# A change to a kernel

A Trainium2 kernel in raw Bass. Each change is traced through the code before it is run; then its result is given, and at the end why.

## The inputs

From the reference program:

~~~python
D_MODEL = 1024
BATCH = 1
SEQ = 512
DEPTH = 1
HEAD_DIM = 64
FOX_HEADS = 8
SB_HEADS = 4
POOL_GROUPS = 4
POOL_WINDOWS = (2, 4, 8, 16)
POOL_GROUP_DIM = 64
FOX_W = FOX_HEADS * HEAD_DIM
SB_W = SB_HEADS * HEAD_DIM
POOL_W = POOL_GROUPS * POOL_GROUP_DIM
D_MIX = FOX_W + POOL_W + SB_W
Q_BLOCK = 128
EPS = 1e-6
NEG = -1e30
IN_SPLITS = (
    FOX_W, FOX_W, FOX_W, FOX_W,
    FOX_HEADS,
    POOL_W, POOL_W,
    SB_W, SB_W, SB_W, SB_W,
)
D_IN = sum(IN_SPLITS)
DEPTH_2 = 2
N_A_LAYERS = DEPTH_2 // 2
N_B_LAYERS = DEPTH_2 - N_A_LAYERS
M_HEADS = 4
M_DV = D_MODEL // M_HEADS
M_DK = M_DV // 2
M_CHUNK = 64
GATE_CAP = 15.0
M_QK_W = M_HEADS * M_DK
M_V_W = M_HEADS * M_DV
M_IN_COLS = 2 * M_QK_W + 2 * M_V_W + 2 * M_HEADS
M_SPLITS = [M_QK_W, 2 * M_QK_W, 2 * M_QK_W + M_V_W, 2 * M_QK_W + 2 * M_V_W, 2 * M_QK_W + 2 * M_V_W + M_HEADS]
A_HEAD_DIM = 64
A_Q_HEADS = D_MODEL // A_HEAD_DIM
A_KV_HEADS = 4
A_GROUP = A_Q_HEADS // A_KV_HEADS
WINDOW = 128
PLE_DIM = 256
def setup_inputs(seed=0):
    out = dict(first_inputs(seed))
    for name, value in second_inputs(seed + 1).items():
        if name != "x":
            out[name + "_2"] = value
    return out
def setup_inputs(seed=0):
    import zlib
    import numpy as np
    out = dict(_drawn_inputs(seed))
    spreads = {}
    factors = {'norm_g': 4.388,
     'q_norm_g': 31.036,
     'k_norm_g': 26.308,
     'pool_scale': 22.882,
     'a_b_igate_2': 200.0,
     'a_head_norm_g_2': 200.0,
     'kv_b_2': 8.0,
     'b_b_q_2': 47.857,
     'b_sinks_2': 8.0,
     'b_b_o_2': 4.247,
     'ple_b_gate_2': 8.0,
     'a_b_fgate_2': 8.0}
    for name, (base, spread) in spreads.items():
        noise = np.random.default_rng([zlib.crc32(name.encode()), seed]).standard_normal(out[name].shape)
        drawn = base * np.exp(spread * noise) if base else spread * noise
        out[name] = __import__('jax').numpy.asarray(drawn.astype(out[name].dtype))
    for name, factor in factors.items():
        out[name] = (out[name] * factor).astype(out[name].dtype)
    return out
~~~

## The kernel

This version passes the check below. Parts that the changes do not touch are left out, as marked.

~~~python
from contextlib import ExitStack
import numpy as np
import concourse.bass as bass
from concourse import mybir
F32 = mybir.dt.float32
F32R = mybir.dt.float32r
I32 = mybir.dt.int32
BF16 = mybir.dt.bfloat16
ACT = mybir.ActivationFunctionType
ALU = mybir.AluOpType
P = 128
T = 512
NT = T // P
D = 1024
KD = D // P
# ... lines 16 to 19 left out
M_HEADS, M_DK, M_DV = 4, 128, 256
# ... lines 21 to 28 left out
RAW_SLOTS, W_SLOTS = 2, 4
X_PARTS = 4
WOVEN = 3
ACC = 4
PACKED_AT = {0: 0, 1: T, 3: T + 3 * P, 2: 2 * T}
# ... lines 34 to 45 left out
        self.first, self.tiles, self.per_tile, self.reader = first, tiles, per_tile, reader
        self.blocks = int(tiles * per_tile)
        self.last = first + self.blocks
        self.act_before, self.dve_before = act_before, dve_before
        self.before = act_before if reader == "act" else dve_before
# ... lines 51 to 59 left out
def constant_columns():
# ... lines 61 to 90 left out
    at, cols = {}, []
    for name, a in parts.items():
        a = np.asarray(a, np.float32)
        at[name] = (sum(x.shape[1] for x in cols), a.shape[1])
        cols.append(a)
    return at, np.ascontiguousarray(np.concatenate(cols, 1))
CONST_AT, CONSTANTS = constant_columns()
# ... lines 98 to 102 left out
PARAM_AT = {}
# ... lines 104 to 123 left out
def build(nc, x, weights, constants, params, positions, ple_in, out):
    with ExitStack() as ctx:
        def sb(name, shape, dt=F32, where=ctx):
            return where.enter_context(nc.sbuf_tensor(name, shape, dt))
        def sem(name):
            return ctx.enter_context(nc.semaphore(name))
        X = sb("X", [P, KD, T])
        A_hi = sb("A_hi", [P, KD, T], F32R)
        A_lo = sb("A_lo", [P, KD, T], F32R)
        W_raw = sb("W_raw", [P, RAW_SLOTS, KD * P])
        W_hi = sb("W_hi", [P, W_SLOTS, KD * P], F32R)
        W_lo = sb("W_lo", [P, W_SLOTS, KD * P], F32R)
        CONST = sb("CONST", [P, CONSTANTS.shape[1]])
# ... lines 137 to 143 stand in the diff
        GK = sb("GK", [P, 1])
        EPS_COL = sb("EPS_COL", [P, 2])
        HOLD, HOLD_ACT = sb("HOLD", [1, 1 + W_SLOTS]), sb("HOLD_ACT", [1, 20])
        IDENT_B, FOX_MASK_B = sb("IDENT_B", [P, P], BF16), sb("FOX_MASK_B", [P, P], BF16)
        BEFORE_B, PAST_B = sb("BEFORE_B", [P, P], BF16), sb("PAST_B", [P, P], BF16)
        BAND_MASK_B, ONE_B = sb("BAND_MASK_B", [P, 2 * P], BF16), sb("ONE_B", [3, P], BF16)
        with ExitStack() as part:
            QK = sb("QK", [P, 8, T], F32, part)
            SBQ, SBK = sb("SBQ", [P, SB_HEADS, T], F32, part), sb("SBK", [P, 2, T], F32, part)
# ... lines 153 to 171 left out
            with ExitStack() as sub:
                ATT = sb("ATT", [P, 2, PACKED], F32, sub)
                SP_T = sb("SP_T", [P, 2, PACKED], F32, sub)
        with ExitStack() as part:
            MQK = sb("MQK", [P, 8, T], F32, part)
# ... lines 177 to 182 left out
            with ExitStack() as sub:
                MG = sb("MG", [36, 3, T], F32, sub)
                ROWS = sb("ROWS", [M_HEADS, 4, T], F32, sub)
# ... lines 186 to 202 left out
        PS = ctx.enter_context(nc.psum_tensor("PS", [P, 8, T], F32))
        def const(name, width=None, row=slice(None), skip=0):
            at, full = CONST_AT[name]
            return CONST[row, at + skip:at + skip + (width or full)]
        def param(name, i=0, rows=slice(None)):
            at = PARAM_AT[name][0]
            return PARAM[rows, at + i:at + i + 1]
        x_in = [sem(f"x_in{part}") for part in range(X_PARTS)]
        c_in, c_rest, p_in, pos_in, ple_got, out_done = (sem(n) for n in (
            "c_in", "c_rest", "p_in", "pos_in", "ple_got", "out_done"))
# ... lines 213 to 215 left out
        sums_read = {"act": sem("sums_read_act"), "dve": sem("sums_read_dve")}
        by_act, by_dve = sums_read["act"], sums_read["dve"]
        a_hi, a_lo = sem("a_hi"), sem("a_lo")
        h_sq, h_hi, h_lo = sem("h_sq"), sem("h_hi"), sem("h_lo")
        p_hi, p_lo = sem("p_hi"), sem("p_lo")
# ... lines 221 to 227 stand in the diff
        v_ready = sem("v_ready")
        zeroed, hold_set = sem("zeroed"), sem("hold_set")
        stage_zeroed = sem("stage_zeroed")
        mix_ready = sem("mix_ready")
        gated = sem("gated")
# ... lines 233 to 243 left out
        m_spread, m_dec, m_scored, m_w, m_weighed, m_den_read, m_var, m_sd, m_normed, m_turned = (
            sem("m_" + n) for n in ("spread", "dec", "scored", "w", "weighed", "den_read", "var", "sd", "normed", "turned"))
# ... lines 246 to 266 left out
        def sink_at(p, h):
            at = PARAM_AT["sinks"][0]
# ... lines 269 to 275 left out
        def packed(buffer, slot, j=None, skip=0, width=None):
            if j is None:
                return buffer[:, slot, :]
            at = PACKED_AT[j] + skip
# ... lines 280 to 288 left out
        class Own:
# ... lines 290 to 295 left out
            def wait(self):
                n = self.n
                if self.loop is not None:
                    n = self.start + (self.n - self.start) + self.loop * self.per
                self.eng.wait_ge(self.s, n)
# ... lines 301 to 326 left out
        def _(pool):
            def split(n, s, use):
                r = s % RAW_SLOTS
                pool.wait_ge(w_in[r], 16 * (use + 1))
                if not early(n, W_SLOTS):
                    pool.wait_ge(block_done, n - W_SLOTS + 1)
                pool.tensor_tensor(HOLD[:, 1 + s:2 + s], HOLD[:, 0:1], HOLD[:, 0:1], ALU.add)
                pool.tensor_scalar(W_hi[:, s, :], W_raw[:, r, :], 1.0, 1.0, ALU.mult, ALU.mult).then_inc(w_hi, 1)
                pool.wait_ge(w_hi, n + 1)
                pool.tensor_tensor(W_lo[:, s, :], W_raw[:, r, :], W_hi[:, s, :].bitcast(F32),
                                   ALU.subtract).then_inc(w_lo, 1)
            pool.memset(HOLD[:], 0.0).then_inc(hold_set, 1)
            pool.wait_ge(hold_set, 1)
            uses = W_SLOTS // RAW_SLOTS
            for n in range(W_SLOTS):
                split(n, n, n // RAW_SLOTS)
            with pool.Fori(1, N_BLOCKS // W_SLOTS) as g:
                for s in range(W_SLOTS):
                    split(g * W_SLOTS + s, s, g * uses + s // RAW_SLOTS)
            for n in range(N_BLOCKS // W_SLOTS * W_SLOTS, N_BLOCKS):
                split(n, n % W_SLOTS, n // RAW_SLOTS)
        @block.tensor
        def _(pe):
            def product(phase, hi, lo, ready, ready_at, beside=None, woven=False,
                        between=None):
                ph = PLAN[phase]
                per = max(1, int(ph.per_tile))
                pe.wait_ge(by_act, ph.act_before)
                if ph.dve_before:
# ... lines 356 to 362 stand in the diff
                            if k == 0:
# ... lines 364 to 369 stand in the diff
                        if between and k == 0:
                            between()
                def tile(i, j):
                    if woven and early(i, WOVEN):
# ... lines 374 to 378 left out
                    bank = j % ACC
                    if not early(i, ACC):
                        pe.wait_ge(sums_read[ph.reader], ph.before + i - ACC + 1)
                    for b in range(per):
                        slot = (ph.first + j * per + b) % W_SLOTS
                        pe.wait_ge(w_lo, i * per + (ph.first + b + 1))
                        for k in range(KD):
                            kk = b * KD + k
                            if early(i, 1):
                                pe.wait_ge(ready, ready_at + kk + 1)
                            w = slice(k * P, k * P + P)
                            first, last = kk == 0, kk == per * KD - 1
                            pe.matmul(PS[:, bank, :], W_hi[:, slot, w], hi[:, kk, :], start=first, stop=False)
                            pe.matmul(PS[:, bank, :], W_lo[:, slot, w], hi[:, kk, :], start=False, stop=False)
                            done = pe.matmul(PS[:, bank, :], W_hi[:, slot, w], lo[:, kk, :], start=False, stop=last)
# ... lines 394 to 396 left out
                grouped(pe, ph.tiles, tile, ACC)
# ... lines 398 to 401 left out
            def turn_values(phase, at):
                ph = PLAN[phase]
                def turn(i):
                    pe.wait_ge(by_act, ph.before + i + 1)
                    if i >= 2:
                        pe.wait_ge(v_ready, at + i - 1)
                    for t in range(NT):
                        mm = pe.transpose(PS[:, beside_bank(i), t * P:t * P + P], SQ[:, i % 2, t * P:t * P + P],
                                          const("ident"))
                    mm.then_inc(turned, 1)
                return turn
# ... lines 413 to 430 stand in the diff
                    pe.wait_ge(c_rest, 16)
                pe.wait_ge(qk_sq, i + 1)
                if i >= 2:
                    pe.wait_ge(qk_sd, i - 1)
                pe.matmul(PS[:, beside_bank(i), :], const("head_mean"), SQ[:, i % 2, :], start=True,
                          stop=True).then_inc(qk_ms, 1)
            def softmax_attention(S, keys, stage, values, mask, log_gates=None):
                PR_, PT_, O_, Q_ = stage
                def turn_outputs(p):
                    pe.wait_ge(S.o_read, p * 2 + 2)
                    for t in range(NT):
                        mm = pe.transpose(PS[:, 2, t * P:t * P + P], O_[:, t, :], const("ident"))
                    mm.then_inc(S.pair_turned, 1)
                def pair(p, k_tile, next_k=None, first=False, last=None):
                    def u(n):
                        return p * 8 + n
                    def scores(pair_, n, k_tile):
                        h, i = n // NT, n % NT
                        first, width = keys(i)
                        bank = 3 + n % 3
# ... lines 451 to 460 left out
                        mm = pe.matmul(PS[:, bank, width - mw:width], IDENT_B[:], mask[:, mask.shape[1] - mw:], start=False,
                                       stop=True)
                        mm.then_inc(S.scored, 1)
                    def transposes(n):
                        first, width = keys(n % NT)
# ... lines 466 to 468 left out
                        for j in range(width // P):
                            mm = pe.transpose(PS[:, 6 + n % 2, j * P:j * P + P], PR_[:, n % 2, j * P:j * P + P],
                                              const("ident"))
                        mm.then_inc(S.turned, 1)
                    def weigh(n):
# ... lines 474 to 478 left out
                        for j in range(width // P):
                            mm = pe.matmul(PS[:, h, i * P:i * P + P], PT_[:, n % 2, j * P:j * P + P],
# ... lines 481 to 500 left out
            def pool_product():
                for c in range(2):
                    pe.wait_ge(pooled, c + 1)
                    at = PARAM_AT["w_pool"][0] + c * P
                    pe.matmul(PS[:, 6 + c, :], PARAM[:, at:at + P], POOLED[:, c, :], start=True,
                              stop=True).then_inc(pool_done, 1)
            def stick_scores(h):
# ... lines 508 to 511 left out
                for j in range(NT):
                    mm = pe.matmul(packed_scores(h, j), SBK[:, h // 2, j * P:j * P + P], SBQ[:, h, j * P:T],
                                   start=j != 3, stop=True, skip_group_check=True)
                mm.then_inc(sb_scored, 1)
            def stick_breaking():
                def sums(h, tiles=range(NT)):
                    pe.wait_ge(sb_sp, NT * (h + 1))
                    for j in tiles:
# ... lines 520 to 524 left out
                        mm = pe.matmul(packed_scores(h, j)[:, 0:P], IDENT_B[:], BEFORE_B[:], start=False, stop=True,
# ... lines 526 to 528 left out
                def gate(i):
                    ph = PLAN["late1"]
                    slot = (ph.first + i) % W_SLOTS
# ... lines 532 to 540 left out
                def weigh(h):
                    c, half = h // 2, slice(h % 2 * HD, h % 2 * HD + HD)
                    pe.wait_ge(sb_att, h + 1)
                    for j in range(NT):
                        mm = pe.matmul(PS[half, 6 + c, j * P:T], V1[:, j, 4 + c, half], packed(ATT, h % 2, j),
# ... lines 546 to 564 left out
            def memory_columns():
                pe.wait_ge(v_ready, 14)
                pe.wait_ge(m_rows, 1)
                for t in range(NT):
                    for r in range(2):
                        mm = pe.transpose(PS[:, 6, (t * 2 + r) * M_HEADS:(t * 2 + r + 1) * M_HEADS],
                                          ROWS[:, r * 3, t * P:t * P + P], const("ident", M_HEADS, slice(0, M_HEADS)))
                mm.then_inc(m_cols_turned, 1)
            def spread_maxima(h):
# ... lines 574 to 578 left out
                for bank in (plain, plain + 1):
                    mm = pe.matmul(PS[:, bank, :], const("select", P, slice(0, M_HEADS), h * P), ROWS[:, 2, :],
                                   start=True, stop=True)
                for t in range(NT):
                    mm = pe.matmul(PS[:, plain + 1, t * P:t * P + P], IDENT_B[:], PAST_B[:], start=False,
                                   stop=True, skip_group_check=True)
                mm.then_inc(m_spread, 1)
            def matrix_memory():
                def scores(h):
                    if h:
                        pe.wait_ge(m_w, h)
                    for j in range(NT):
                        mm = pe.matmul(packed_scores(1, j), MQK[:, 2 * h + 1, j * P:j * P + P], MQK[:, 2 * h, j * P:T],
                                       start=j != 3, stop=True, skip_group_check=True)
                    mm.then_inc(m_scored, 1)
                def weigh(h):
# ... lines 595 to 599 left out
                    for i in range(NT):
                        for j in range(i + 1):
                            weights = packed(DEC, h, j, (i - j) * P, P)
                            pe.matmul(memory_out(h, i), weights, V2[:, j, h, 0:M_DV], start=j == 0, stop=j == i)
                            mm = pe.matmul(PS[:, 3, i:i + 1], weights, V2[:, j, h, M_DV:M_DV + 1], start=j == 0,
                                           stop=j == i)
                    mm.then_inc(m_weighed, 1)
# ... lines 607 to 613 left out
            def turn_memory(f):
                h, c = f // 2, f % 2
                pe.wait_ge(m_normed, NT * (3 if f in (3, 4) else h + 1))
                if f == 5:
                    pe.wait_ge(m_den_read, M_HEADS)
                for t in range(NT):
# ... lines 620 to 632 stand in the diff
                product(phase, A_hi, A_lo, a_lo, KD * A_STAGE[stage], beside=beside, woven=woven,
                        between=between)
            def project(l, i):
                ph = PLAN[f"proj{l}"]
                n, quarter = ph.first + i // 4, i % 4
                if i == 0:
# ... lines 639 to 645 stand in the diff
                    slot = n % W_SLOTS
                    pe.matmul(PS[:, i % ACC, :], W_hi[:, slot, w], P_hi[:, k, :], start=k == 0, stop=False)
                    pe.matmul(PS[:, i % ACC, :], W_lo[:, slot, w], P_hi[:, k, :], start=False, stop=False)
                    mm = pe.matmul(PS[:, i % ACC, :], W_hi[:, slot, w], P_lo[:, k, :], start=False, stop=k == 1)
                mm.then_inc(block_done if quarter == 3 else proj_part, 1)
            def mlp(l):
# ... lines 652 to 659 stand in the diff
                ph = PLAN["rope3"]
                pe.wait_ge(by_act, ph.before + i + 1)
                if i >= 2:
                    pe.wait_ge(roped, i - 1)
                pe.matmul(PS[:, beside_bank(i), :], const("rope"), RAWQ[:, i % 2, :], start=True,
# ... lines 665 to 722 left out
        def _(act):
            own = Own(act, act_own)
            held, tables = [0], [8]
            def sums(phase, step):
                ph = PLAN[phase]
                def tile(i, j):
                    act.wait_ge(block_done, (i + 1) * int(ph.per_tile) + ph.first)
                    step(i, PS[:, j % ACC, :], ph.before + i)
                grouped(act, ph.tiles, tile, ACC)
            def split(source, k, stage, ready, at):
                act.wait_ge(ready, at)
                act.activation(A_hi[:, k, :], source, ACT.Copy).then_inc(a_hi, 1)
            def hold():
                at = held[0] = held[0] % 8 + 1
                act.activation(HOLD_ACT[:, at:at + 1], HOLD_ACT[:, 0:1], ACT.Copy)
            def load_table(func):
                at = tables[0] = tables[0] + 1
                act.activation(HOLD_ACT[:, at:at + 1], HOLD_ACT[:, 0:1], func)
            def log_one_plus_exp(dst, src):
                own(act.activation(dst, src, ACT.Abs))
                own.wait()
                own(act.activation(dst, dst, ACT.Exp, scale=-1.0))
                own.wait()
                return act.activation(dst, dst, ACT.Ln, bias=1.0)
# ... lines 747 to 751 left out
            def first_norm():
                act.wait_ge(zeroed, 1)
                load_table(ACT.Sqrt)
                for k in range(KD):
                    if k % (KD // X_PARTS) == 0:
                        act.wait_ge(x_in[k // (KD // X_PARTS)], 16)
                    if k >= 2:
# ... lines 759 to 765 stand in the diff
                act.activation(FF[:, 0, :], bank[0:FOX_HEADS], ACT.Identity, bias=param("b_f", 0, slice(0, FOX_HEADS))).then_inc(by_act, 1)
                act.wait_ge(by_act, at + 1)
                log_one_plus_exp(FF[:, 1, :], FF[:, 0, :]).then_inc(fox_soft, 1)
            def head_sd(i):
                act.wait_ge(qk_ms, i + 1)
                if i >= 2:
                    act.wait_ge(qk_normed, i - 1)
                act.activation(MIX[:, i % 2, :], PS[:, 4 + i % 2, :], ACT.Sqrt, bias=EPS_COL[:, 0:1]).then_inc(qk_sd, 1)
            def fox_qk(i, bank, at):
                act.activation(QK[:, i, :], bank, ACT.Copy).then_inc(by_act, 1)
                act.wait_ge(by_act, at + 1)
                if i >= 2:
                    act.wait_ge(qk_ms, i - 1)
                act.activation(SQ[:, i % 2, :], QK[:, i, :], ACT.Square).then_inc(qk_sq, 1)
                if i:
                    head_sd(i - 1)
            def sb_pool(i, bank, at):
                if i < 2:
                    act.activation(SBQ[0:HD, 2 * i, :], bank[0:HD], ACT.Copy, scale=QK_SCALE)
                    act.activation(SBQ[HD:P, 2 * i + 1, :], bank[HD:P], ACT.Copy, scale=QK_SCALE).then_inc(by_act, 1)
                elif i < 4:
                    act.activation(SBK[:, i - 2, :], bank, ACT.Copy).then_inc(by_act, 1)
                else:
                    act.activation(PX[:, i - 4, PAD:], bank, ACT.Copy).then_inc(by_act, 1)
            def values(at_v, bias=False):
                def step(i, bank, at):
                    if i >= 2:
                        act.wait_ge(turned, at_v + i - 1)
                    if bias:
                        act.activation(SQ[:, i % 2, :], bank, ACT.Identity, bias=param("b_v", i)).then_inc(by_act, 1)
                    else:
                        act.activation(SQ[:, i % 2, :], bank, ACT.Copy).then_inc(by_act, 1)
# ... lines 798 to 803 left out
            def softmax_attention(S, keys, stage, mixed_at=None, sinks=False):
                PR_, PT_, Q_ = stage
# ... lines 806 to 886 left out
            def memory_gates(i, bank, at):
                act.activation(MG[:, 0, :], bank[0:36], ACT.Identity, bias=param("b_gates", 0, slice(0, 36))).then_inc(by_act, 1)
                act.wait_ge(by_act, at + 1)
                act.activation(MG[:, 1, :], MG[:, 0, :], ACT.Tanh, scale=1.0 / CAP).then_inc(m_tanh, 1)
# ... lines 891 to 895 left out
            def memory_columns():
# ... lines 897 to 899 left out
                act.activation(MCOL[:, :, 1, :], cols[:, :, 1, :], ACT.Exp, scale=-1.0).then_inc(m_cols, 1)
                act.wait_ge(m_cols, 1)
            def decays():
                for h in range(M_HEADS):
                    act.wait_ge(m_spread, h + 1)
                    plain = spread_bank(h)
                    for j in range(NT):
                        u = MCOL[:, j, 0, h:h + 1]
                        if j + 1 < NT:
                            act.activation(packed(DEC, h, j, P), PS[:, plain, (j + 1) * P:T], ACT.Exp, bias=u)
                        last = act.activation(packed(DEC, h, j, 0, P), PS[:, plain + 1, j * P:j * P + P], ACT.Exp, bias=u)
                    last.then_inc(m_dec, 1)
            def matrix_memory():
                load_table(ACT.Sqrt)
                for h in range(M_HEADS):
                    act.wait_ge(m_var, h + 1)
                    act.activation(SMALL[:, 12 + 4 * h:16 + 4 * h], SMALL[:, 12 + 4 * h:16 + 4 * h], ACT.Sqrt,
                                   bias=EPS_COL[:, 1:2]).then_inc(m_sd, 1)
                for f in range(KD):
                    split(MIX[:, f % 2, :], f, 3, mix_ready, 16 + f + 1)
            def squares(phase, n):
                ph = PLAN[phase]
# ... lines 922 to 938 stand in the diff
                    base = HALF_FF * (2 * l + half)
                    def hidden(i, bank, at):
                        slot = (i if isinstance(i, int) else at_j[0]) % 2
                        if not early(i, 2):
                            act.wait_ge(h_sq, i + (base - 1))
                        act.activation(RELU[:, slot, :], bank, ACT.Relu).then_inc(by_act, 1)
                        act.wait_ge(h_sq, i + (base + 1))
                        hold()
                        act.activation(H_hi[:, i, :], SQR[:, slot, :], ACT.Copy).then_inc(h_hi, 1)
                    ph = PLAN[f"up{l}{letter}"]
                    at_j = [0]
                    def tile(i, j):
                        at_j[0] = j
                        act.wait_ge(block_done, i + (ph.first + 1))
                        hidden(i, PS[:, j, :], None)
                    grouped(act, ph.tiles, tile, ACC)
# ... lines 955 to 960 left out
            def embed(l):
                ph = PLAN[f"proj{l}"]
                def projected(i):
                    if i % 4 == 3:
                        act.wait_ge(block_done, ph.first + i // 4 + 1)
                    else:
                        act.wait_ge(proj_part, 6 * l + i // 4 * 3 + i % 4 + 1)
                    act.activation(PROJ[:, i, :], PS[:, i % ACC, :], ACT.Copy).then_inc(by_act, 1)
# ... lines 969 to 1040 left out
        def _(dve):
# ... lines 1042 to 1045 left out
            def prepare():
# ... lines 1047 to 1052 left out
                dve.memset(EPS_COL[:, 0:1], EPS).then_inc(zeroed, 1)
                dve.wait_ge(zeroed, 1)
            def angles():
# ... lines 1056 to 1061 left out
                own.wait()
                own(dve.tensor_scalar(TURN[:], ANG[:], 1.0 / two_pi, magic, ALU.mult, ALU.add))
                own.wait()
                own(dve.tensor_scalar(TURN[:], TURN[:], magic, None, ALU.subtract))
                own.wait()
                for c in (c1, c2, c3):
                    own(dve.scalar_tensor_tensor(out=ANG[:], in0=TURN[:], scalar=-c, in1=ANG[:], op0=ALU.mult, op1=ALU.add))
                    own.wait()
                top = float(np.nextafter(np.float32(np.pi), np.float32(0)))
                own(dve.tensor_scalar(ANG[:], ANG[:], top, -top, ALU.min, ALU.max))
                own.wait()
                own(dve.tensor_scalar(ROT_TMP[:], ANG[:], float(np.pi / 2), -two_pi, ALU.is_gt, ALU.mult))
                own.wait()
                dve.scalar_tensor_tensor(out=TURN[:], in0=ANG[:], scalar=float(np.pi / 2), in1=ROT_TMP[:], op0=ALU.add,
                                         op1=ALU.add).then_inc(angle_ready, 1)
                dve.wait_ge(angle_ready, 1)
                dve.tensor_scalar(TURN[:], TURN[:], top, -top, ALU.min, ALU.max).then_inc(angle_ready, 1)
            def add_square(i, n_before):
                dve.wait_ge(sq_ready, n_before + i + 1)
                if i:
                    dve.wait_ge(sq_added, n_before + i)
                dve.tensor_tensor(SQSUM[:], SQSUM[:], SQ[:, i % 2, :], ALU.add).then_inc(sq_added, 1)
# ... lines 1084 to 1104 stand in the diff
                    dve.scalar_tensor_tensor(out=MIX[:, k % 2, :], in0=X[:, k, :], scalar=param("norm_g", k), in1=PS[:, 6, :],
                                             op0=ALU.mult, op1=ALU.mult).then_inc(mix_ready, 1)
                    if k:
                        low_part(k - 1, 0, MIX[:, (k - 1) % 2, :])
                low_part(KD - 1, 0, MIX[:, (KD - 1) % 2, :])
            def running_sum(out, rows_in):
                n = out.shape[0]
                return dve.tensor_tensor_scan(out, MEAN[0:n, :], rows_in, 0.0, ALU.mult, ALU.add)
            def fox_gates():
                dve.wait_ge(fox_soft, 1)
                own(dve.scalar_tensor_tensor(out=FF[:, 2, :], in0=FF[:, 0, :], scalar=0.0, in1=FF[:, 1, :], op0=ALU.min,
                                             op1=ALU.subtract))
                own.wait()
                own(running_sum(FF[:, 1, :], FF[:, 2, :]))
                own.wait()
                own(dve.tensor_scalar(FF[:, 0, :], FF[:, 1, :], -1.0, None, ALU.mult))
                own.wait()
                for part in range(3):
                    dve.tensor_copy(FF_PART[:, part, :], FF[:, 0, :]).then_inc(fox_rows, 1)
                    if part < 2:
                        dve.wait_ge(fox_rows, part + 1)
                        own(dve.tensor_tensor(FF[:, 0, :], FF[:, 0, :], FF_PART[:, part, :], ALU.subtract))
                        own.wait()
            def fox_qk():
                for i in range(8):
                    dve.wait_ge(qk_sd, i + 1)
                    own(dve.reciprocal(MIX[:, i % 2, :], MIX[:, i % 2, :]))
                    own.wait()
                    g = GK[:, 0:1] if i < 4 else param("k_norm_g")
                    dve.scalar_tensor_tensor(out=QK[:, i, :], in0=QK[:, i, :], scalar=g, in1=MIX[:, i % 2, :],
                                             op0=ALU.mult, op1=ALU.mult).then_inc(qk_normed, 1)
# ... lines 1136 to 1220 left out
            def stick_breaking():
                def softplus(h):
# ... lines 1223 to 1225 left out
                    dve.scalar_tensor_tensor(out=packed(SP_T, h % 2), in0=packed_scores(h), scalar=0.0, in1=packed(ATT, h % 2),
                                             op0=ALU.max, op1=ALU.add).then_inc(sb_sp1, 1)
                    dve.wait_ge(sb_sp1, h + 1)
                    for j in range(NT):
                        diagonal = packed(SP_T, h % 2, j)[:, 0:P]
                        dve.tensor_tensor(diagonal, diagonal, const("before_mul"), ALU.mult).then_inc(sb_sp, 1)
                def low(k):
                    low_part(k, KD, mixed1(k))
                def mix(c):
                    dve.wait_ge(sb_weighed, 2 * c + 2)
                    dve.wait_ge(late_gates, 1)
                    dve.tensor_tensor(mixed1(6 + c), PS[:, 6 + c, :], G1[:, 6 + c, :], ALU.mult).then_inc(mix_ready, 1)
                softplus(0)
                softplus(1)
                for c in range(2):
                    dve.tensor_tensor(mixed1(4 + c), PX[:, c, PAD:], G1[:, 4 + c, :], ALU.mult).then_inc(mix_ready, 1)
# ... lines 1242 to 1244 left out
                    low(k)
                for c in range(2):
                    mix(c)
                    if c:
                        low(6)
# ... lines 1250 to 1260 stand in the diff
                    dve.wait_ge(block_done, ph.first + (i + 1) * ph.per_tile)
                    if scale and not bias:
                        dve.scalar_tensor_tensor(out=X[:, i, :], in0=X[:, i, :], scalar=scale, in1=PS[:, i % ACC, :],
# ... lines 1264 to 1293 stand in the diff
                    dve.wait_ge(centred, KD * n + k + 1)
                    dve.tensor_tensor(X[:, k, :], X[:, k, :], PS[:, 6, :], ALU.mult).then_inc(normed, 1)
# ... lines 1296 to 1302 stand in the diff
                    base, ph = HALF_FF * (2 * l + half), PLAN[f"up{l}{letter}"]
                    def tile(i, j):
                        slot = j % 2
                        dve.wait_ge(by_act, i + (ph.before + 1))
                        if not early(i, 2):
                            dve.wait_ge(h_lo, i + (base - 1))
                        dve.tensor_tensor(SQR[:, slot, :], RELU[:, slot, :], RELU[:, slot, :], ALU.mult).then_inc(h_sq, 1)
                        dve.wait_ge(h_hi, i + (base + 1))
                        dve.tensor_tensor(H_lo[:, i, :], SQR[:, slot, :], H_hi[:, i, :].bitcast(F32),
                                          ALU.subtract).then_inc(h_lo, 1)
                    grouped(dve, ph.tiles, tile, ACC)
                    if half == 1:
                        dve.wait_ge(p_hi, l + 1)
                        dve.tensor_tensor(P_lo[:], RELU[:], P_hi[:].bitcast(F32), ALU.subtract).then_inc(p_lo, 1)
# ... lines 1317 to 1320 left out
            def embed(l):
                ph = PLAN[f"gate{l}"]
                for i in range(KD):
                    dve.wait_ge(by_act, ph.before + i + 1)
                    dve.tensor_tensor(GATE[:, i, :], GATE[:, i, :], PROJ[:, i, :], ALU.mult).then_inc(gated, 1)
                    dve.wait_ge(gated, KD * l + i + 1)
                    dve.tensor_tensor(X[:, i, :], X[:, i, :], GATE[:, i, :], ALU.add).then_inc(embedded, 1)
# ... lines 1328 to 1348 left out
            def matrix_memory():
# ... lines 1350 to 1354 left out
                def small(name, h, i=None):
                    at = {"sd": 12, "r": 28}[name] + NT * h
                    return SMALL[:, at:at + NT] if i is None else SMALL[:, at + i:at + i + 1]
                den = SMALL[:, 44:48]
                def statistics(h):
                    r, var = small("r", h), small("sd", h)
# ... lines 1361 to 1425 left out
            dve.tensor_copy(IDENT_B[:], const("ident"))
# ... lines 1427 to 1430 left out
            dve.tensor_copy(ONE_B[:], const("one", P, slice(0, 3)))
# ... lines 1432 to 1512 left out
    def col(v, at=0):
# ... lines 1514 to 1559 left out
~~~

## The check

Each version is built for the chip and then run in the instruction-level simulator with its race detector on. The run must end, and the outputs must be finite and agree with the reference within bounds. A version can fail by a data race, a semaphore race, a deadlock, NaN or inf, wrong values, a read of memory that it has not written, or a refusal by the build. The simulator fills memory that was never written with NaN and refuses most reads of bytes that still belong to an earlier tile. The race detector takes semaphore waits and drains, with what follows from them, as order. Queue order serves between TensorE's matmuls and transposes, except in the row-tile case below; on another engine it does not order a compute instruction's write after an earlier compute instruction's read, whatever the distance. It also counts as data races, when nothing orders them, two engines on one PSUM bank and 32-partition quadrant, reads included; two matmuls from different row tiles of one tiling mode into one bank and quadrant; and two Pool instructions in which different Q7 cores both read or both write the same 16 partitions, the cores being counted from each operand's start partition. A wait on an engine's compute instruction covers its earlier compute instructions. Most reads of SBUF or PSUM bytes last written under another tensor's name are refused, padding included.

## Change 1, to the kernel above

~~~diff
--- before.py
+++ after.py
@@ -137,7 +137,7 @@
         PARAM = sb("PARAM", [P, N_PARAMS])
         SUM, SQSUM = sb("SUM", [P, T]), sb("SQSUM", [P, T])
         SQ = sb("SQ", [P, 2, T])
-        MEAN, RSTD = sb("MEAN", [P, T]), sb("RSTD", [P, T])
+        MEAN = sb("MEAN", [P, T])
         COS, SIN = sb("COS", [P, T]), sb("SIN", [P, T])
         MIX = sb("MIX", [P, 2, T])
         SMALL = sb("SMALL", [P, 64])
@@ -221,7 +221,8 @@
         sq_ready, sum_added, sq_added = sem("sq_ready"), sem("sum_added"), sem("sq_added")
         stats_done, mean_ready = sem("stats_done"), sem("mean_ready")
         var_ready, sd_ready = sem("var_ready"), sem("sd_ready")
-        diag_ready, rstd_ready = sem("diag_ready"), sem("rstd_ready")
+        rstd_cols, rstd_ready = sem("rstd_cols"), sem("rstd_ready")
+        mean_cols = sem("mean_cols")
         centred, normed, x_ready = sem("centred"), sem("normed"), sem("x_ready")
         act_own, dve_own = sem("act_own"), sem("dve_own")
         turned = sem("turned")
@@ -356,7 +357,7 @@
                     pe.wait_ge(by_dve, ph.dve_before)
                 def weave():
                     for k in range(KD):
-                        pe.wait_ge(ready, ready_at + k + 1)
+                        pe.wait_ge(a_hi, ready_at + k + 1)
                         w = slice(k * P, k * P + P)
                         for i in range(WOVEN):
                             slot = (ph.first + i) % W_SLOTS
@@ -364,6 +365,9 @@
                                 pe.wait_ge(w_lo, ph.first + i + 1)
                             pe.matmul(PS[:, i, :], W_hi[:, slot, w], hi[:, k, :], start=k == 0, stop=False)
                             pe.matmul(PS[:, i, :], W_lo[:, slot, w], hi[:, k, :], start=False, stop=False)
+                        pe.wait_ge(a_lo, ready_at + k + 1)
+                        for i in range(WOVEN):
+                            slot = (ph.first + i) % W_SLOTS
                             done = pe.matmul(PS[:, i, :], W_hi[:, slot, w], lo[:, k, :], start=False, stop=k == KD - 1)
                             if k == KD - 1:
                                 done.then_inc(block_done, 1)
@@ -413,18 +417,21 @@
             def angles():
                 pe.wait_ge(pos_float, 1)
                 pe.matmul(PS[:, 6, :], const("one", row=slice(0, 1)), POS_F[:], start=True, stop=True).then_inc(pos_wide, 1)
-            def norm_columns(source, at):
+            def norm_columns(source, bank):
                 for t in range(NT):
-                    mm = pe.matmul(PS[:, 5, at + t:at + t + 1], source[:, t * P:t * P + P], const("mean", 1), start=True,
+                    mm = pe.matmul(PS[:, bank, t:t + 1], source[:, t * P:t * P + P], const("mean", 1), start=True,
                                    stop=True)
                 return mm
             def spread_rstd(n):
-                pe.wait_ge(diag_ready, NT * (n + 1))
-                pe.matmul(PS[:, 6, :], const("one"), RSTD[:], start=True, stop=True).then_inc(rstd_ready, 1)
+                pe.wait_ge(rstd_cols, n + 1)
+                for t in range(NT):
+                    mm = pe.matmul(PS[:, 6, t * P:t * P + P], SMALL[:, 48 + t:49 + t].broadcast_to([P, P]), const("ident"),
+                                   start=True, stop=True)
+                mm.then_inc(rstd_ready, 1)
             def first_norm():
                 pe.wait_ge(c_in, 16)
                 pe.wait_ge(sq_added, KD)
-                norm_columns(SQSUM, NT).then_inc(stats_done, 1)
+                norm_columns(SQSUM, 5).then_inc(stats_done, 1)
                 spread_rstd(0)
             def head_norm(i):
                 if i == 0:
@@ -620,13 +627,13 @@
                     mm = pe.transpose(PS[:, TURNED_BANK[f], t * P:t * P + P], H2F[:, h, t, c * P:c * P + P],
                                       const("ident"))
                 mm.then_inc(m_turned, 1)
-            def layer_stats(n, behind_sums=lambda: None, behind_rstd=lambda: None):
-                pe.wait_ge(sum_added, KD * (n + 1))
+            def layer_stats(n, before_sums=lambda: None, behind_rstd=lambda: None):
+                before_sums()
+                pe.wait_ge(sum_added, (KD - 1) * (n + 1))
+                norm_columns(SUM, 7).then_inc(mean_cols, 1)
+                pe.wait_ge(sq_added, KD + (KD - 1) * (n + 1))
+                norm_columns(SQSUM, 5).then_inc(stats_done, 1)
                 pe.matmul(PS[:, 4, :], const("mean"), SUM[:], start=True, stop=True).then_inc(mean_ready, 1)
-                norm_columns(SUM, 0)
-                pe.wait_ge(sq_added, KD * (n + 2))
-                norm_columns(SQSUM, NT).then_inc(stats_done, 1)
-                behind_sums()
                 spread_rstd(n + 1)
                 behind_rstd()
             def from_a(phase, stage, beside=None, woven=False, between=None):
@@ -639,7 +646,9 @@
                     pe.wait_ge(p_lo, l + 1)
                 if quarter == 0:
                     pe.wait_ge(w_lo, n + 1)
-                if i >= ACC:
+                if i < ACC:
+                    pe.wait_ge(by_dve, ph.dve_before - ACC + i + 1)
+                else:
                     pe.wait_ge(by_act, ph.before + i - ACC + 1)
                 for k in range(2):
                     w = slice((quarter * 2 + k) * P, (quarter * 2 + k + 1) * P)
@@ -652,8 +661,7 @@
                 for half, letter in enumerate("ab"):
                     from_a(f"up{l}{letter}", f"ln{2 * l}", woven=half == 0)
                     product(f"down{l}{letter}", H_hi, H_lo, h_lo, HALF_FF * (2 * l + half))
-                layer_stats(2 * l + 1, lambda: [project(l, i) for i in (0, 1)],
-                            lambda: [project(l, i) for i in range(2, KD)])
+                layer_stats(2 * l + 1, lambda: project(l, 0), lambda: [project(l, i) for i in range(1, KD)])
             def embed(l):
                 from_a(f"gate{l}", f"ln{2 * l + 1}", woven=True)
             def rope_swap(i):
@@ -759,7 +767,7 @@
                         act.wait_ge(sq_added, k - 1)
                     act.activation(SQ[:, k % 2, :], X[:, k, :], ACT.Square).then_inc(sq_ready, 1)
                 act.wait_ge(stats_done, 1)
-                act.activation(SMALL[:, 48:52], PS[:, 5, NT:2 * NT], ACT.Sqrt, bias=EPS_COL[:, 0:1]).then_inc(sd_ready, 1)
+                act.activation(SMALL[:, 48:52], PS[:, 5, 0:NT], ACT.Sqrt, bias=EPS_COL[:, 0:1]).then_inc(sd_ready, 1)
                 for k in range(KD):
                     split(MIX[:, k % 2, :], k, 0, mix_ready, k + 1)
             def fox_gates(i, bank, at):
@@ -922,17 +930,17 @@
                 load_table(ACT.Sqrt)
                 for i in range(KD):
                     act.wait_ge(by_dve, ph.before + i + 1)
-                    if i >= 2:
-                        act.wait_ge(sq_added, KD * (n + 1) + i - 1)
-                    act.activation(SQ[:, i % 2, :], X[:, i, :], ACT.Square).then_inc(sq_ready, 1)
+                    if i >= 3:
+                        act.wait_ge(sq_added, KD + (KD - 1) * n + i - 2)
+                    act.activation(SQ[:, i % 2, :] if i else PS[:, 6, :], X[:, i, :], ACT.Square).then_inc(sq_ready, 1)
             def layer_norm(n, g, b, stage, between=lambda k: None):
                 act.wait_ge(var_ready, n + 1)
                 act.activation(SMALL[:, 48:52], SMALL[:, 56:60], ACT.Sqrt, bias=EPS_COL[:, 1:2]).then_inc(sd_ready, 1)
                 between(0)
                 for k in range(KD):
                     act.wait_ge(normed, KD * n + k + 1)
+                    act.activation(A_hi[:, k, :], X[:, k, :], ACT.Identity, scale=param(g, k), bias=param(b, k)).then_inc(a_hi, 1)
                     act.activation(X[:, k, :], X[:, k, :], ACT.Identity, scale=param(g, k), bias=param(b, k)).then_inc(x_ready, 1)
-                    split(X[:, k, :], k, stage, x_ready, KD * n + k + 1)
                     between(k + 1)
             def mlp(l):
                 for half, letter in enumerate("ab"):
@@ -1084,21 +1092,16 @@
             def mix_slot(k, stage_at):
                 if k >= 2:
                     dve.wait_ge(a_lo, stage_at + k - 1)
-            def diagonals(n):
+            def reciprocal_columns(n):
                 rstd = SMALL[:, 48:52]
                 dve.wait_ge(sd_ready, n + 1)
-                own(dve.reciprocal(rstd, rstd))
-                own.wait()
-                for t in range(NT):
-                    dve.tensor_scalar(RSTD[:, t * P:t * P + P], const("ident"), SMALL[:, 48 + t:49 + t], None,
-                                      ALU.mult).then_inc(diag_ready, 1)
+                dve.reciprocal(rstd, rstd).then_inc(rstd_cols, 1)
             def first_norm():
                 for k in range(KD):
                     add_square(k, 0)
                 dve.wait_ge(p_in, 16)
                 own(dve.tensor_scalar(GK[:, 0:1], param("q_norm_g"), QK_SCALE, None, ALU.mult))
-                dve.wait_ge(c_in, 16)
-                diagonals(0)
+                reciprocal_columns(0)
                 dve.wait_ge(rstd_ready, 1)
                 for k in range(KD):
                     mix_slot(k, 0)
@@ -1250,11 +1253,16 @@
                 low(7)
             def residual(phase, n=None, scale=None, bias=None):
                 ph = PLAN[phase]
-                if n is not None:
-                    own(dve.memset(SUM[:], 0.0))
-                    own(dve.memset(SQSUM[:], 0.0))
-                    own.wait()
+                def add_square_to(i):
+                    if i:
+                        dve.wait_ge(sq_ready, KD * (n + 1) + i + 1)
+                        if i > 1:
+                            dve.wait_ge(sq_added, KD + (KD - 1) * n + i - 1)
+                        out = PS[:, 6, :] if i + 1 < KD else SQSUM[:]
+                        dve.tensor_tensor(out, PS[:, 6, :], SQ[:, i % 2, :], ALU.add).then_inc(sq_added, 1)
                 for i in range(KD):
+                    if n is not None and i:
+                        add_square_to(i - 1)
                     if bias:
                         own(dve.tensor_scalar(X[:, i, :], X[:, i, :], scale, param(bias, i), ALU.mult, ALU.add))
                         own.wait()
@@ -1264,30 +1272,31 @@
                                                  op0=ALU.mult, op1=ALU.add).then_inc(by_dve, 1)
                     else:
                         dve.tensor_tensor(X[:, i, :], X[:, i, :], PS[:, i % ACC, :], ALU.add).then_inc(by_dve, 1)
-                    if n is not None:
+                    if n is not None and i:
                         dve.wait_ge(by_dve, ph.before + i + 1)
-                        if i:
-                            dve.wait_ge(sum_added, KD * n + i)
-                        dve.tensor_tensor(SUM[:], SUM[:], X[:, i, :], ALU.add).then_inc(sum_added, 1)
-                        if i:
-                            add_square(i - 1, KD * (n + 1))
+                        if i > 1:
+                            dve.wait_ge(sum_added, (KD - 1) * n + i - 1)
+                        out = PS[:, 7, :] if i + 1 < KD else SUM[:]
+                        dve.tensor_tensor(out, PS[:, 7, :] if i > 1 else X[:, 0, :], X[:, i, :],
+                                          ALU.add).then_inc(sum_added, 1)
                 if n is not None:
-                    add_square(KD - 1, KD * (n + 1))
+                    add_square_to(KD - 1)
             def layer_norm(n, stage_at):
                 mean, square, var = SMALL[:, 48:52], SMALL[:, 52:56], SMALL[:, 56:60]
                 def centre(k):
                     dve.tensor_tensor(X[:, k, :], X[:, k, :], PS[:, 4, :], ALU.subtract).then_inc(centred, 1)
-                dve.wait_ge(stats_done, n + 2)
-                own(dve.tensor_copy(mean, PS[:, 5, 0:NT]))
+                dve.wait_ge(mean_cols, n + 1)
+                own(dve.tensor_copy(mean, PS[:, 7, 0:NT]))
                 own.wait()
                 own(dve.tensor_tensor(square, mean, mean, ALU.mult))
                 own.wait()
-                own(dve.tensor_tensor(var, PS[:, 5, NT:2 * NT], square, ALU.subtract))
+                dve.wait_ge(stats_done, n + 2)
+                own(dve.tensor_tensor(var, PS[:, 5, 0:NT], square, ALU.subtract))
                 own.wait()
                 dve.tensor_scalar(var, var, 0.0, None, ALU.max).then_inc(var_ready, 1)
+                reciprocal_columns(n + 1)
                 dve.wait_ge(mean_ready, n + 1)
                 centre(0)
-                diagonals(n + 1)
                 centre(1)
                 dve.wait_ge(rstd_ready, n + 2)
                 for k in range(KD):
@@ -1296,7 +1305,9 @@
                     if k + 2 < KD:
                         centre(k + 2)
                     if k:
+                        dve.wait_ge(x_ready, KD * n + k)
                         low_part(k - 1, stage_at, X[:, k - 1, :])
+                dve.wait_ge(x_ready, KD * (n + 1))
                 low_part(KD - 1, stage_at, X[:, KD - 1, :])
             def mlp(l):
                 for half, letter in enumerate("ab"):
~~~

### Trace

1. The diff, hunk by hunk.
   - RSTD [P, T] is dropped, so SBUF shrinks.
   - Semaphore `diag_ready` goes; `rstd_cols` and `mean_cols` appear.
   - `weave` waits `a_hi` before the two hi products, then `a_lo` before the lo product.
   - `norm_columns` takes a bank and writes columns 0..3. `spread_rstd` becomes four broadcast matmuls into bank 6.
   - `layer_stats` has new counts, mean columns in bank 7, and `before_sums` first.
   - `project` waits `by_dve` for i < 4. `mlp` runs `project(l, 0)` early and 1..7 late.
   - ACT `first_norm` reads PS[5, 0:NT].
   - ACT `squares` puts tile 0 in PS[6]. ACT `layer_norm` writes A_hi straight from X, then X in place.
   - DVE: `diagonals` becomes `reciprocal_columns`, and a `c_in` wait goes. `residual` accumulates in PS[7] and PS[6], with seven increments per layer. `layer_norm` is reordered, and low parts wait `x_ready`.

2. `weave`. At k = 0, PE waits `a_hi >= ready_at+1`, issues W_hi·hi with start=True and W_lo·hi on banks 0, 1, 2, then waits `a_lo >= ready_at+1` for the lo products. At k = 7 the third product carries stop and increments `block_done`. Both semaphores step once per k, so `ready_at` serves both. Each bank holds one open group. This hunk closes.

3. `spread_rstd`. out[m, q] = sum over p of SMALL[p, 48+t]·ident[p, q] = rstd of token q in tile t, which is what the diagonal gave. The weights are fp32 in SBUF with free step 0. The four start=True matmuls clear bank 6's bits, but nothing accumulates, so the data stays. The wait `rstd_cols >= n+1` matches one increment per norm. DVE next writes SMALL[48:52] in the following norm, after it has waited on `rstd_ready`, so PE's reads are over.

4. Removed `dve.wait_ge(c_in, 16)`. Is DVE's later `tensor_copy(IDENT_B[:], const("ident"))` still ordered? If it runs after `first_norm`, `rstd_ready >= 1` comes from PE behind its own `c_in` wait. If it runs before, this wait never covered it. Its position is left out, but both cases leave the removal harmless.

5. Sum chain. At i = 1, DVE adds X0 and X1 into PS[7]. At i = 2 it waits `sum_added >= 7n+1` and adds X2. At i = 7 it waits 7n+6 and writes SUM. PE waits 7(n+1), then writes bank 7 columns, so DVE's bank 7 accesses are complete. DVE reads them after `mean_cols >= n+1`. Each add has one PSUM input, and its output is fp32. The old SUM was read by PE before `mean_ready`, on which DVE waited.

6. Square chain. ACT tile 0 waits for the first residual `by_dve`, which covers DVE's earlier reads of bank 6. DVE at i = 1 waits `sq_ready >= 8(n+1)+2`, which covers PS[6] and SQ slot 1. At i = 2 it waits `sq_added >= 8+7n+1`; at i = 7 it waits 8+7n+6 and writes SQSUM. ACT at i = 3 reuses slot 1 after `sq_added >= 8+7n+1`, which is exactly the add of square 1. At i = 7 it waits 8+7n+5, the add of square 5. PE waits 8+7(n+1). All counts agree.

7. `project(l, 0)`. It waits `by_dve >= dve_before-3`, which is five tiles of the eight in the last residual, provided `dve_before` counts that phase. Tile 4 is bank 0's last, and tiles 5..7 are in banks 1..3. For i = 3 the wait is all eight. Could ACT's `between(0)` deadlock, since it may evacuate projections? `sd_ready` is issued before it; that frees DVE's reciprocal, then PE's spread, then project 1. There is no cycle.

8. DVE `layer_norm`. `mean_cols`, then the own waits, `stats_done >= n+2`, and `var_ready`; ACT takes Sqrt and increments `sd_ready`; the reciprocal waits `sd_ready >= n+2`. PE's mean matmul waits on nothing of these. Low part k-1 waits `x_ready >= 8n+k`, that is k results of this norm. The last waits 8(n+1). These match.

9. ACT `layer_norm`. At k = 0 it waits `normed >= 8n+1`, then runs:
   `act.activation(A_hi[:, k, :], X[:, k, :], ACT.Identity, ...).then_inc(a_hi, 1)`
   `act.activation(X[:, k, :], X[:, k, :], ACT.Identity, ...).then_inc(x_ready, 1)`.
   The first reads X[:, 0, :], 128 partitions by 512 fp32. The second writes those same bytes. Does anything order that write after the first's read? No wait stands between them: `between(k + 1)` comes after both, and `normed` was awaited before both. The first increments `a_hi`, but ACT does not wait on it here. The old code wrote X first and `split` waited `x_ready` before reading, so it had order. The race detector states that queue order off TensorE does not put a write after an earlier read, whatever the distance. The Trainium skill's page "SBUF — State Buffer" only separates engine ports and gives no such order either.

10. Could another path close it? PE waits `a_hi` in `weave`, and DVE's low part may wait it, but neither signals ACT between the two instructions. DVE's `x_ready` wait comes after the write. At k = 4 the wait `normed >= 8n+5` orders DVE's multiplication before both activations, not one activation after the other. At k = 7 it is the same. The pair is unordered at every k of every layer norm.

11. A_hi's own reuse: ACT writes it after `normed`, which follows `rstd_ready` from PE, which sits behind the products that read the old A_hi. That is fine. Values in A_hi and in X come from the same expression, so the low part is consistent, and no numeric fault appears.

12. Weighing. Steps 2 to 8 close on counts and orders. Step 9 leaves a write-after-read between two ScalarE instructions on X[:, k, :] with no semaphore between them, regardless of schedule, first at layer norm 0, k = 0. Nothing earlier was found to fail. The forecast is a data race reported by the detector.

Verdict before the run: it fails with a data race (chance of passing: 6 in 100).

### Result

The version passed the check. It also gave the right result on a Trainium2 chip.

## Why change 1 passed

A near version failed with a data race:

~~~text
PsumBankConflict: PSUM bank conflict (core 0): DVE READ(PS) and the earlier PE WRITE(PS) both use PSUM bank 5, partitions 0-31, and nothing orders them: the earlier instruction is PE instruction #2283 and engine DVE is only synchronized with PE instructions through #2279.
Prior Instruction I-2912 :  PE Matmult out=[dt.float32@PS_set+2567:[[4096, 128], [1, 1]]] in=[dt.float32@CONST_set+128:[[2211, 128], [1, 1]], dt.float32@SQSUM_set+384:[[512, 128], [1, 128]]] start_tensor_calc=True stop_tensor_calc=True tile_size=(128, 128) tile_position=(0, 0)  update:S[stats_done]++1
[cut]
~~~

From that version to this one (the hunks that bear on the fault; 2 others are left out):

~~~diff
--- before.py
+++ after.py
@@ -418,7 +418,7 @@
                 pe.wait_ge(pos_float, 1)
                 pe.matmul(PS[:, 6, :], const("one", row=slice(0, 1)), POS_F[:], start=True, stop=True).then_inc(pos_wide, 1)
-            def norm_columns(source, at):
+            def norm_columns(source, bank):
                 for t in range(NT):
-                    mm = pe.matmul(PS[:, 5, at + t:at + t + 1], source[:, t * P:t * P + P], const("mean", 1), start=True,
+                    mm = pe.matmul(PS[:, bank, t:t + 1], source[:, t * P:t * P + P], const("mean", 1), start=True,
                                    stop=True)
                 return mm
@@ -631,7 +631,7 @@
                 before_sums()
                 pe.wait_ge(sum_added, (KD - 1) * (n + 1))
-                norm_columns(SUM, 0).then_inc(mean_cols, 1)
+                norm_columns(SUM, 7).then_inc(mean_cols, 1)
                 pe.wait_ge(sq_added, KD + (KD - 1) * (n + 1))
-                norm_columns(SQSUM, NT).then_inc(stats_done, 1)
+                norm_columns(SQSUM, 5).then_inc(stats_done, 1)
                 pe.matmul(PS[:, 4, :], const("mean"), SUM[:], start=True, stop=True).then_inc(mean_ready, 1)
                 spread_rstd(n + 1)
@@ -1287,10 +1287,10 @@
                     dve.tensor_tensor(X[:, k, :], X[:, k, :], PS[:, 4, :], ALU.subtract).then_inc(centred, 1)
                 dve.wait_ge(mean_cols, n + 1)
-                own(dve.tensor_copy(mean, PS[:, 5, 0:NT]))
+                own(dve.tensor_copy(mean, PS[:, 7, 0:NT]))
                 own.wait()
                 own(dve.tensor_tensor(square, mean, mean, ALU.mult))
                 own.wait()
                 dve.wait_ge(stats_done, n + 2)
-                own(dve.tensor_tensor(var, PS[:, 5, NT:2 * NT], square, ALU.subtract))
+                own(dve.tensor_tensor(var, PS[:, 5, 0:NT], square, ALU.subtract))
                 own.wait()
                 dve.tensor_scalar(var, var, 0.0, None, ALU.max).then_inc(var_ready, 1)
~~~

The riskiest place is the early mean read. DVE now starts on the mean columns after `mean_cols`, while PE goes on to the SQSUM columns behind its `sq_added` wait, which does not cover that read.

The near version put both in bank 5. Its message names PE #2283, which writes `PS_set+2567` = 5·512 + 7, the last SQSUM column, and increments `stats_done`. DVE is ordered only through #2279, four matmuls earlier, which fits the last `mean_cols` matmul. The DVE read is likely `tensor_copy(mean, PS[:, 5, 0:NT])`. Different columns do not help: the message and the Trainium skill's page "PSUM — Partial Sum Buffer" both make bank × quadrant the unit.

This version has `norm_columns(SUM, 7).then_inc(mean_cols, 1)` and `tensor_copy(mean, PS[:, 7, 0:NT])`. After `mean_cols` the printed PE work of the norm goes to banks 5, 4, 6 and the projection banks 0 to 3. The bank 5 read follows `dve.wait_ge(stats_done, n + 2)`. PE's own bank 7 writes wait for all seven `sum_added` increments.

The ACT pair on X was not reported either. No printed semaphore separates it. The skill gives ScalarE a strict FIFO queue, and the chip run was right.

The trace in hindsight. Step 9 went wrong. It took `act.activation(A_hi[:, k, :], X[:, k, :], ...)` followed by the in-place `act.activation(X[:, k, :], X[:, k, :], ...)` as a certain report, from the check's sentence that queue order does not put a write after an earlier read. The pair is as printed, with no wait between, yet the run passed. The stated rule and the result disagree here, and which allowance the detector makes is not shown.

Step 9 also said the skill gives no such order after looking only at the SBUF page. The PSUM and TensorE pages call ScalarE's queue strict FIFO, which makes harm on the chip unlikely. The old `x_ready` wait protected a read after a write, a different hazard. Step 10 carried the same conclusion to every k of every layer norm, and step 12 repeated it as a forecast.

Step 5 followed bank 7's order correctly, though its first add has no PSUM input (X0 and X1 are both in SBUF) and the others have one; it never asked what PE writes while DVE reads it. `norm_columns(SQSUM, 5)` after `norm_columns(SUM, 7)`, with no wait for DVE's mean read between, shows why the banks differ here. The counts in steps 5 to 8 hold on recount.

To carry over. When a reader is released after the first of two groups of PE results, check that the second group writes another PSUM bank or 32-partition quadrant, that the reader waits for it, or that PE waits for the read; disjoint columns are not enough. For a ScalarE read followed by a ScalarE write of the same bytes, do not count the engine's strict FIFO queue as order in the detector: plan a wait or an explicit drain, though this in-place pair passed without one.
